# A change to a kernel

A Trainium2 kernel in Tile. Each change is traced through the code before it is run; then its result is given, and at the end why.

## The inputs

From the reference program:

~~~python
D_MODEL = 1024
BATCH = 1
SEQ = 256
DEPTH = 2
GRID_W = 64
CTX_LEN = 256
EPS = 1e-6
N_BRANCH = 3
M_HEADS = 4
M_DH = 128
M_WIDTH = M_HEADS * M_DH
M_CHUNK = 128
M_CONV = 3
M_FGATE_BIAS_LO = 3.0
M_FGATE_BIAS_HI = 6.0
A_HEADS = 8
A_NOPE = 64
A_ROPE = 32
A_VDIM = 64
A_QRANK = 384
A_KVRANK = 256
A_WIDTH = A_HEADS * A_VDIM
ATT_SCALE = (A_NOPE + A_ROPE) ** -0.5
Q_BLOCK = 128
ROPE_THETA = 10000.0
G_GROUPS = 4
G_CHUNK = 128
G_WIDTH = 512
G_DG = G_WIDTH // G_GROUPS
N_GROUPS = 4
EXP_PER_GROUP = 4
N_EXPERTS = N_GROUPS * EXP_PER_GROUP
TOP_K = 2
D_EXPERT = 512
IN_SPLIT = (M_WIDTH, M_WIDTH, M_WIDTH, M_WIDTH, 4 * M_HEADS, A_QRANK, A_KVRANK, A_ROPE,
            G_WIDTH, G_WIDTH, D_MODEL, D_MODEL, D_MODEL)
D_IN = sum(IN_SPLIT)
kernel_name = 'hybrid_mlstm_mla_gmlp_hmoe_diffusion_block'
~~~

The reference program's inputs, by name, type and shape:

~~~text
x: float32 [1, 256, 1024]
c: float32 [1, 1024]
ctx: float32 [1, 256, 1024]
c_ctx: float32 [1024]
w_ada: float32 [2, 1024, 6144]
b_ada: float32 [2, 6144]
norm1: float32 [2, 1024]
norm2: float32 [2, 1024]
final_norm: float32 [1024]
w_in: float32 [2, 1024, 6832]
m_conv: float32 [2, 3, 1024]
m_gate_b: float32 [2, 16]
m_norm: float32 [2, 512]
a_qnorm: float32 [2, 384]
a_wuq: float32 [2, 384, 768]
a_kvnorm: float32 [2, 256]
a_wukv: float32 [2, 256, 1024]
g_ws: float32 [2, 4, 128, 128]
g_bs: float32 [2, 4, 128]
g_vnorm: float32 [2, 512]
w_pa: float32 [2, 512, 1024]
w_pb: float32 [2, 512, 1024]
w_pc: float32 [2, 512, 1024]
w_out: float32 [2, 1024, 1024]
r_group: float32 [2, 1024, 4]
r_group_b: float32 [2, 4]
r_expert: float32 [2, 1024, 16]
r_expert_b: float32 [2, 16]
e_w1: float32 [2, 16, 1024, 512]
e_w3: float32 [2, 16, 1024, 512]
e_w2: float32 [2, 16, 512, 1024]
~~~

## The kernel

This version passes the check below. Parts that the changes do not touch are left out, as marked.

~~~python
from contextlib import ExitStack
import numpy as np
import concourse.bass as bass
import concourse.tile as tile
from concourse import mybir
from concourse.bass import ds
from concourse.masks import make_identity
from concourse._compat import with_exitstack
F32 = mybir.dt.float32
F32R = mybir.dt.float32r
BF16 = mybir.dt.bfloat16
I32 = mybir.dt.int32
AF = mybir.ActivationFunctionType
ALU = mybir.AluOpType
AX = mybir.AxisListType
PSUM = bass.MemoryType.PSUM
DRAM = bass.MemoryType.DRAM
P = 128
D = 1024
KT = 8
TC = 256
T = 512
EPS = 1e-6
NE = 16
DE = 512
NH = 4
AH = 8
ASC = 96 ** -0.5
BIG = float(2 ** 20)
SEGS = ((0, 0, TC), (1, TC, T))
C_BADA, C_N1, C_N2, C_CONV, C_QN, C_KVN, C_MN, C_GVN, C_MGB, C_FN, NVEC = 0, 48, 56, 64, 88, 91, 93, 97, 101, 102, 110
O_MQ, O_MK, O_MV, O_MO, O_MG, O_AQ, O_AKV, O_AKR, O_GU, O_GV, O_BRA, O_BRB, O_BRC = (
    0, 512, 1024, 1536, 2048, 2064, 2448, 2704, 2736, 3248, 3760, 4784, 5808)
PRE0 = 19
HMIX = 3
LATER = 1000
POOL0 = (4,5,7,10)
GAT = (2, 1)
OUT = (3, 4)
AHEAD0 = 8
LATE = 2
WHO0 = "00010011"
WHO1 = "00100000"
POST0 = 19
PRE1 = 16
POST1 = 22
FIRST0 = ['b2']*4+['a']+['h']*4+['a']*2+['wa']*2+['w']*2+['h']*4+['b2']*4+['e2']*2+['t2']*4
RING0 = ['w']*2+['b2']*4+['wa']*2+['h']*8
FIRST1 = ["x"]+["h","h","h","h","w","wa","a","a","a","ah"]+["t2"]*2
RING1 = ["h","h","h","h","w","wa","a","a","a","ah"]
TURN = 8
READY0 = 4
FIXED = 2
WIDE = 10
ORDER = ((0,), (1,), (10, 11), (2,), (3,), (12, 13), (4,), (5,), (14, 15), (6,), (7,), (8,), (9,))
EARLY1 = ((0, 1), (14, 15), (16, 17), (), (), (), ())
WHO = ("01010101", "0101")
TAGS = dict(ad=2, a=9, w=2, wa=2, wh=2, wl=2, h=8, t2=4, e1=2, e2=2, cz=2, b2=6)
SMALL = dict(r8=2, rt=2, gkr=1, mx=4, ars=4, ge=2, dn=2, oh=9, A=2, eq=2, eqm=2, tb=2, sw1=2, frs=2)
class Ctx:
    def t(self, shape, dt, tag, name=None):
        return self.sb.tile(shape, dt, name=name or tag, tag=tag, bufs=TAGS[tag])
    def s(self, shape, dt, tag, name=None):
        return self.sp.tile(shape, dt, name=name or tag, tag=tag, bufs=SMALL.get(tag, 1))
    def mm(self):
        return self.pm.tile([P, 512], F32, name="mm", tag="mm")
    def bank(self, shape, name):
        return self.ps.tile(shape, F32, name=name, tag="sm")
def preload(g, after, func):
    with g.tc.issue_after(after.ins):
        g.nc.scalar.preload_act_table(func)
def mm3(nc, ps, lh, ll, rh, rl, first, last):
    nc.tensor.matmul(ps, lh, rh, start=first, stop=False)
    nc.tensor.matmul(ps, lh, rl, start=False, stop=False)
    return nc.tensor.matmul(ps, ll, rh, start=False, stop=last)
ROWS = dict(a=4, b2=1, cz=1, t2=1, e2=1)
def unit_rows(tag):
    return ROWS.get(tag, 2)
def split_from(g, hi, lo, src, eng=None):
    g.nc.scalar.activation(hi, src, AF.Copy)
    (eng or g.nc.vector).tensor_tensor(lo, src, hi.bitcast(F32), op=ALU.subtract)
class Pipe:
    def __init__(self, g, tags, look, hl_tags):
        self.g, self.tags, self.look, self.hl_tags = g, tags, look, hl_tags
        self.units, self.items, self.raws, self.ready = [], [], {}, []
        self.single, self.half, self.loaded = False, None, 0
        self.pos = self.hl_i = self.pool = self.ahead = 0
    def add(self, key, parts, kt, nk, kind=""):
        tag = self.tags(len(self.units))
        nk = min(unit_rows(tag), nk)
        u = len(self.units)
        self.units.append((tag, parts, kt, nk))
        step = 2 if kind != "raw" else nk
        for o in range(0, nk, step):
            self.items.append((key, kt + o, min(step, nk - o), u, o, kind))
        return nk
    def add_matrix(self, key, parts, K, kind=""):
        kt = 0
        while kt < K:
            kt += self.add(key, parts, kt, K - kt, kind)
    def load(self, n):
        while self.loaded < min(n, len(self.units)):
            self.load_unit(self.loaded)
            self.loaded += 1
    def load_unit(self, u):
# ... lines 106 to 110 left out
        if tag == "x":
# ... lines 112 to 116 left out
            return
        if tag == "ah":
            if self.half is None:
                self.half = g.t([P, 2, 2, 512], F32, "a", "wraw")
# ... lines 121 to 131 left out
    def fill(self, n):
        g = self.g
        while len(self.ready) < min(n, len(self.items)):
# ... lines 135 to 143 left out
            else:
                hi, lo = g.t([P, 2, 512], F32R, "wh", "whi"), g.t([P, 2, 512], F32R, "wl", "wlo")
            self.hl_i += 1
            if kind == "kv":
# ... lines 148 to 157 left out
    def peek(self):
        return self.items[self.pos][0]
    def next(self, key):
        self.fill(self.pos + 1 + self.look)
        k, kt, nk = self.items[self.pos][0:3]
        assert k == key, (k, key)
        r = self.ready[self.pos]
        self.ready[self.pos] = None
        self.pos += 1
        return kt, nk, r
    def matrix(self, key, K):
        kt = 0
        while kt < K:
            k0, nk, r = self.next(key)
            assert k0 == kt
            yield kt, nk, r
            kt += nk
            if self.g.ticking:
                tick(self.g)
            early(self.g)
def sweep(nk, n, last):
    return [(kk, c) for c in range(n) for kk in range(nk)] if last else [(kk, c) for kk in range(nk) for c in range(n)]
def fm_group(g, key, K, nch, rhs, ncols, evac):
    ps = [g.mm() for _ in range(nch)]
    for kt, nk, (hi, lo) in g.pipe.matrix(key, K):
        for kk, c in sweep(nk, nch, kt + nk == K):
            k = kt + kk
            rh, rl = rhs(k, c)
            cs = slice(c * P, (c + 1) * P)
            mm3(g.nc, ps[c][:, 0:ncols[c]], hi[:, kk, cs], lo[:, kk, cs], rh, rl, k == 0, k == K - 1)
    for c in range(nch):
        evac(c, ps[c][:, 0:ncols[c]])
def tm_group(g, key, K, tiles, lhs, evac):
    ps = [g.mm() for _ in tiles]
    for kt, nk, (hi, lo) in g.pipe.matrix(key, K):
        for kk, i in sweep(nk, len(tiles), kt + nk == K):
            k = kt + kk
            lh, ll = lhs(k, tiles[i])
            mm3(g.nc, ps[i], lh, ll, hi[:, kk, :], lo[:, kk, :], k == 0, k == K - 1)
    for i, t in enumerate(tiles):
        evac(t, ps[i])
def ada_load(g, l, col, w, k0, nk, tag):
    per = {"a": 8, "wa": 4, "h": 4}[tag] * 256 // w
    res = []
    for k in range(k0, k0 + nk, per):
        raw = g.t([P, per, w], F32, tag, "adw")
        g.nc.sync.dma_start(raw, g.w_ada[l][k * P:(k + per) * P, col:col + w].rearrange("(k p) f -> p k f", p=P))
        res += [raw[:, i, :] for i in range(per)]
    return res
class Ada:
    def __init__(self, g, l, pieces, w=512):
        self.g, self.l, self.pieces, self.w = g, l, pieces, w
        self.k = 0
    def left(self):
        return 2 * len(self.pieces) - self.k // 4
    def load(self, tag, ahead=0):
        k = self.k + 4 * ahead
        return ada_load(self.g, self.l, self.pieces[k // KT] * self.w, self.w, k % KT, 4, tag)
    def step(self, raws=None, hold=False):
        g = self.g
        nc, l, n, w = g.nc, self.l, len(self.pieces), self.w
        if raws is None:
            raws = self.load("wa")
        if self.k == 0:
            self.ps = g.bank([P, w], "adps")
        for raw in raws:
# ... lines 224 to 230 left out
    def finish(self):
        g = self.g
        nc, l, n, w = g.nc, self.l, len(self.pieces), self.w
        nch = w // P
        ev = g.t([P, 512], F32, "t2", "ev")[:, 0:w]
        nc.scalar.activation(ev, self.ps, AF.Copy)
        po = g.bank([P, nch, 32], "adpo")
        for c in range(nch):
            nc.tensor.matmul(po[:, c, 0:2 * n], ev[:, c * P:(c + 1) * P], g.lsel[:, 0:2 * n], start=True, stop=True)
        i = 0
        while i < n:
            m = i
            while m + 1 < n and self.pieces[m + 1] == self.pieces[m] + 1:
                m += 1
            a, b = nch * self.pieces[i], nch * (self.pieces[m] + 1)
            nc.vector.tensor_tensor(g.ada[l][:, a:b, :].rearrange("p (j c) s -> p c j s", c=nch),
                                    po[:, :, 2 * i:2 * m + 2].rearrange("p c (j s) -> p c j s", s=2),
                                    g.vec[l][:, C_BADA + a:C_BADA + b].rearrange("p (j c) -> p c j", c=nch)[:, :, :, None].to_broadcast([P, nch, m + 1 - i, 2]),
                                    op=ALU.add)
            i = m + 1
class Rows:
    def __init__(self, g, chunks):
        self.g, self.chunks = g, list(chunks)
        self.raws, self.k = [], 0
    def left(self):
        return len(self.chunks) - self.k
    def load(self, n):
        g = self.g
        while len(self.raws) < min(n, len(self.chunks)):
            l, j, _ = self.chunks[len(self.raws)]
            raw = g.t([P, D], F32, "ad", "adw")
            r = (j - 16 if l == 0 else 32 + j) * P
            g.nc.sync.dma_start(raw, g.w_adt[r:r + P, :])
            self.raws.append(raw)
    def step(self):
        g = self.g
        self.load(self.k + 2)
        l, j, conds = self.chunks[self.k]
        raw = self.raws[self.k]
        for s in conds:
            out = raw if s == conds[-1] else g.t([P, D], BF16, "t2", "prod")
            with g.tc.high_priority(offset=-LATER):
                g.nc.vector.tensor_tensor_reduce(out=out, in0=raw, in1=g.cbc[:, s, :], scale=1.0,
                                                 scalar=g.vec[l][:, C_BADA + j:C_BADA + j + 1], op0=ALU.mult, op1=ALU.add,
                                                 accum_out=g.ada[l][:, j, s:s + 1])
        self.raws[self.k] = None
        self.k += 1
def tick(g, n=1):
    for _ in range(n):
        if g.rows.left():
            g.rows.step()
def early(g):
    if g.first:
        g.first.pop(0)()
def norm_sums(g, xcols, width, dve_busy=False, ss=None):
    nc = g.nc
    n = len(xcols)
    ss = g.bank([P, 512], "ss") if ss is None else ss
    for i in range(n):
        sq = g.t([P, 512], F32, "t2", "sq")
        if i % 2 == 0 or dve_busy:
            nc.scalar.activation(sq[:, 0:width], xcols[i], AF.Square)
        else:
            nc.vector.tensor_tensor(sq[:, 0:width], xcols[i], xcols[i], op=ALU.mult)
        r = 32 * (i % 4)
        nc.tensor.matmul(ss[r:r + 32, 0:width], g.ones[:, 0:32], sq[:, 0:width], start=(i < 4), stop=(i + 4 >= n))
    return ss
def token_rstd(g, ss, ng, nt, dim, pt):
    nc = g.nc
    sp = g.t([P, 512], F32, "t2", "sp")
    nc.vector.tensor_copy(sp[0:32 * ng, 0:nt * P], ss[0:32 * ng, 0:nt * P])
    for i in range(nt):
        nc.tensor.matmul(pt[:, i:i + 1], sp[0:32 * ng, i * P:(i + 1) * P], g.lsel[0:32 * ng, 0:1], start=True, stop=True)
    rs = g.s([P, 4], F32, "nrs")
    g.last = nc.scalar.activation(rs[:, 0:nt], pt[:, 0:nt], AF.Sqrt, scale=1.0 / dim, bias=g.eps)
    nc.vector.reciprocal(rs[:, 0:nt], rs[:, 0:nt])
    return rs
def norm_rstd(g, xcols, width, dim, ss=None, between=None):
    nc = g.nc
    nt = width // P
    ss = ss or norm_sums(g, xcols, width)
    rs = token_rstd(g, ss, min(len(xcols), 4), nt, dim, g.bank([P, 4], "sst"))
    if between:
        between()
    rr = g.bank([P, 512], "rr")
    for i in range(nt):
        nc.tensor.matmul(rr[:, i * P:(i + 1) * P], rs[:, i:i + 1].to_broadcast([P, P]), g.ident, start=True, stop=True)
    return rr
def modulation(g, l, which, A):
    nc = g.nc
    sh, sc, nv = (0, 8, C_N1) if which == 1 else (24, 32, C_N2)
    def scale(k, n):
        nc.vector.scalar_tensor_tensor(A[:, k:k + n, :], g.ada[l][:, sc + k:sc + k + n, :], 1.0,
                                       g.vec[l][:, nv + k:nv + k + n, None].to_broadcast([P, n, 2]), op0=ALU.add, op1=ALU.mult)
    return A, lambda k, s: g.ada[l][:, sh + k, s:s + 1], scale
def norm_mixer(g, l, between=None, then=None):
    nc = g.nc
# ... lines 328 to 330 left out
    g.ss = None
    A, B, scale = modulation(g, l, 1, g.s([P, KT, 2], F32, "A"))
    def chunk(k):
        if k % 2 == 0:
            scale(k, 2)
        u = g.t([P, 512], F32, "t2", "u")
        if l and k % HMIX:
            nc.vector.tensor_tensor(u, g.xT[:, k, :], rr, op=ALU.mult)
            for s, a, b in SEGS:
                nc.scalar.activation(u[:, a:b], u[:, a:b], AF.Identity, scale=A[:, k, s:s + 1], bias=B(k, s))
            split_from(g, g.h[k][:, 0, :], g.h[k][:, 1, :], u)
            return
# ... lines 343 to 348 left out
def h_cols(g, k, a, b):
    return g.h[k][:, 0, a:b], g.h[k][:, 1, a:b]
R_LO, R_HI = slice(64, 96), slice(96, 128)
def rotate(g, dst, src):
    nc = g.nc
    t1 = g.s([P, 256], F32, "rt")
    nc.vector.tensor_tensor(t1[R_LO, :], src[R_LO, :], g.rope[R_LO, 0, :], op=ALU.mult)
    t2 = g.s([P, 256], F32, "rt")
    nc.vector.tensor_tensor(t2[R_LO, :], src[R_HI, :], g.rope[R_HI, 1, :], op=ALU.mult)
    nc.vector.tensor_tensor(dst, t1[R_LO, :], t2[R_LO, :], op=ALU.add)
def attention_proj(g, l):
    nc = g.nc
# ... lines 361 to 365 left out
    def ev1(c, ps):
        if c < 3:
            nc.scalar.activation(aqr[:, c, 0:wq], ps, AF.Copy)
        else:
            nc.vector.tensor_copy(g.gkr, ps)
# ... lines 371 to 375 left out
    def normed(raw, rr, n, width, col):
        if n * width <= 1024:
            hl = g.t([P, 2, n, width], F32R, "a", "nhl")
            hi, lo = hl[:, 0], hl[:, 1]
        else:
            hi, lo = [g.t([P, n, width], F32R, "a", "nhl") for _ in range(2)]
        for c in range(n):
            u = g.t([P, 512], F32, "t2", "u")
            nc.vector.scalar_tensor_tensor(u[:, 0:width], raw[:, c, 0:width], g.vec[l][:, col + c:col + c + 1],
                                           rr[:, 0:width], op0=ALU.mult, op1=ALU.mult)
            split_from(g, hi[:, c, 0:width], lo[:, c, 0:width], u[:, 0:width])
        return hi, lo
# ... lines 388 to 402 left out
        def evq(c, ps):
            if c < 2:
                for i in range(2):
                    nc.scalar.activation(qT(gi * 4 + 2 * c + i)[0:64, 0:wq], ps[i * 64:(i + 1) * 64], AF.Copy)
                return
            for i in range(4 if lc else 0):
                nc.scalar.activation(qT(gi * 4 + i)[R_LO, 0:lc], ps[i * 32:(i + 1) * 32, 0:lc], AF.Copy)
            nc.vector.tensor_tensor(rs, ps[:, lc:wq], g.rope[:, 1, :], op=ALU.mult)
            nc.vector.tensor_tensor(rc, ps[:, lc:wq], g.rope[:, 0, :], op=ALU.mult)
# ... lines 412 to 414 left out
        def turn():
            pw = g.bank([P, 256], "pw")
            nc.tensor.matmul(pw, g.swap, rs, start=True, stop=True)
            for i in range(4):
                f = slice(i * 32, (i + 1) * 32)
                nc.vector.tensor_tensor(qT(gi * 4 + i)[R_LO, lc:wq], rc[f], pw[f], op=ALU.add)
# ... lines 421 to 425 left out
        _, _, (hi, lo) = g.pipe.next(("ukv", gi))
# ... lines 427 to 454 left out
def attention(g, l, hp, qT, kT, va, yb):
# ... lines 456 to 458 left out
    for qt in range(q0, 4):
# ... lines 460 to 463 left out
        for h in (2 * hp, 2 * hp + 1):
# ... lines 465 to 469 left out
            nc.vector.tensor_scalar(nm, mx, -ASC, None, op0=ALU.mult)
            pr = g.t([P, 512], F32, "e1", "pr")
            rs = g.s([P, 1], F32, "ars")
            last = nc.scalar.activation(pr[:, 0:w], sc[:, 0:w], AF.Exp, scale=ASC, bias=nm, accum_out=rs)
            rc = g.s([P, 1], F32, "ars", "arc")
            nc.vector.reciprocal(rc, rs)
            nc.vector.tensor_scalar(pr[:, 0:w], pr[:, 0:w], rc, None, op0=ALU.mult)
            pt = g.bank([P, 4, P], "pt")
            for j in range(nk):
                nc.tensor.transpose(pt[:, j, :], pr[:, j * P:(j + 1) * P], g.ident)
            pts.append(g.t([P, 4, P], F32, "e2", "pts"))
            if h % 2:
                nc.vector.tensor_copy(pts[-1][:, 0:nk, :], pt[:, 0:nk, :])
# ... lines 483 to 491 left out
def mlstm_gates(g, l):
# ... lines 493 to 505 left out
    with g.tc.issue_after(last.ins):
        nc.scalar.preload_act_table_set("natural_log_exp_and_others")
    e2 = g.s([P, 4, 2, 4], F32, "ge", "ge2")
    nc.scalar.activation(e2, e, AF.Exp, scale=-1.0)
    e3 = g.s([P, 4, 2, 4], F32, "ge", "ge3")
    nc.scalar.activation(e3, e2, AF.Ln, bias=1.0)
    lf = g.s([P, 4, 2, 4], F32, "lf")
    nc.vector.scalar_tensor_tensor(lf.rearrange("p a b c -> p (a b) c"),
# ... lines 514 to 535 left out
    be = g.s([8, 4], F32, "be")
# ... lines 537 to 558 left out
    M = g.s([P, 4, 2, 4], F32, "M")
# ... lines 560 to 582 left out
def conv_half(g, l, which):
# ... lines 584 to 587 left out
    def evac(c, ps):
        col = C_CONV + which * 4 + c
        wt = lambda tap: g.vec[l][:, col + 8 * tap:col + 8 * tap + 1]
        z = y[:, c, lo_t:T]
        nc.scalar.activation(z, ps, AF.Copy, scale=wt(1))
        for s, x0, x1 in segs:
            x0, x1 = x0 - lo_t, x1 - lo_t
            nc.vector.scalar_tensor_tensor(z[:, x0 + 1:x1], ps[:, x0:x1 - 1], wt(0), z[:, x0 + 1:x1], op0=ALU.mult, op1=ALU.add)
            nc.vector.scalar_tensor_tensor(z[:, x0:x1 - 1], ps[:, x0 + 1:x1], wt(2), z[:, x0:x1 - 1], op0=ALU.mult, op1=ALU.add)
# ... lines 597 to 624 left out
def mlstm(g, l, gates, qc, kc, ktok, v1):
# ... lines 626 to 629 left out
    ST = {}
# ... lines 631 to 633 left out
    for j in range(4):
        for d in range(2):
# ... lines 636 to 638 left out
            if j < 3:
                kw = g.t([P, NH, 129], F32, "b2", "kw")
                nc.vector.tensor_tensor(kw, v1[:, t], ee[:, 2, j, d, :, None].to_broadcast([P, NH, 129]), op=ALU.mult)
                Cn = g.t([P, NH, 129], F32, "b2", "C")
                for hp in range(2):
                    pc = g.bank([P, 2, 129], "pc")
# ... lines 645 to 653 left out
            if need_out:
                if t not in ST:
                    ps = g.bank([P, NH, P], "pst")
                    for h in range(NH):
                        nc.tensor.matmul(ps[:, h, :], kc[:, h, ts_], qc[:, h, ts_], start=True, stop=True)
                    ST[t] = g.t([P, NH, P], F32, "cz", "ST")
                    nc.scalar.activation(ST[t], ps, AF.Copy)
                pw = g.bank([P, NH, P], "pw")
# ... lines 662 to 665 left out
                W = g.t([P, NH, P], F32, "e1", "W")
                for h in range(NH):
                    last = nc.scalar.activation(W[:, h, :], pw[:, h, :], AF.Exp, bias=a_[:, j, d, h:h + 1])
                PT = g.t([P, NH, P], F32, "e1", "PT")
                nc.vector.tensor_tensor(PT, ST[t], W, op=ALU.mult)
                nd = g.t([P, NH, 129], F32, "b2", "nd")
                for hp in range(2):
                    hsl = slice(hp * 2, hp * 2 + 2)
# ... lines 674 to 692 left out
                else:
                    hb = g.t([P, NH, P], F32, "e2", "hb")
                    nc.vector.tensor_tensor(hb, nd[:, :, 0:128], dn[:, :, None].to_broadcast([P, NH, P]), op=ALU.mult)
                    nc.vector.tensor_tensor(hs[:, t], hs[:, t], hb, op=ALU.add)
# ... lines 697 to 699 left out
def out_tiles(l):
    return range(4) if l == 0 else range(2, 4)
def gate_proj(g, l):
    nc = g.nc
    w = g.w_in[l]
    tiles = out_tiles(l)
    lo_t = tiles[0] * P
    res = []
    for off in (O_MO, O_GV):
        dst = g.t([P, 4, 512], F32, "a", "gp")
        tm_group(g, ("gp", off), KT, tiles, lambda k, t: h_cols(g, k, t * P, (t + 1) * P),
                 lambda t, ps, dst=dst: nc.scalar.activation(dst[:, t, :], ps, AF.Copy))
        res.append(dst)
    gu = g.t([P, 4, 512], F32, "a", "gu")
    fm_group(g, "gu", KT, 4, lambda k, c: h_cols(g, k, lo_t, T), [T - lo_t] * 4,
             lambda c, ps: nc.scalar.activation(gu[:, c, lo_t:T], ps, AF.Copy))
    return res[0], res[1], gu
def group_squares(g, ms, src, tiles, eng=None):
    nc = g.nc
    for t in tiles:
        sq = g.t([P, 4, P], F32, "t2", "sqg")
        v = src(t)
        (eng or nc.vector).tensor_tensor(sq, v, v, op=ALU.mult)
        nc.vector.tensor_reduce(ms[:, t, :], sq, axis=AX.X, op=ALU.add)
def gmlp(g, l, gv, gu, ms, after):
    nc = g.nc
    tiles = out_tiles(l)
    lo_t = tiles[0] * P
    gws = g.t([P, 4, P], F32, "t2", "gws")
    nc.gpsimd.dma_start(gws, g.gws_d[l])
    gbs = g.t([P, 4, P], F32, "t2", "gbs")
    nc.gpsimd.dma_start(gbs, g.gbs_d[l:l + 1].to_broadcast([P, 4, P]))
    with g.tc.issue_after(after.ins):
# ... lines 733 to 737 left out
    with g.tc.issue_after(last.ins):
        last = nc.scalar.activation(sl, sl, AF.Sqrt, scale=1.0 / P, bias=g.eps)
    nc.vector.reciprocal(sl, sl)
    ms = ms[:, 0]
    def gated():
        yc = g.t([P, 4, 512], F32, "a", "yc")
        for t in tiles:
# ... lines 745 to 747 left out
            for c in range(4):
                nc.tensor.matmul(ps[:, c, :], v[:, c, :], gws[:, c, :], start=True, stop=True)
            y = g.t([P, 4, P], F32, "t2", "yg")
            ts_ = slice(t * P, (t + 1) * P)
            for c in range(4):
# ... lines 753 to 758 left out
    tiles = out_tiles(l)
# ... lines 760 to 772 left out
def hi_lo(g, wd, name):
    if wd == T:
        return [g.t([P, 4, T], F32R, "a", name) for _ in range(2)]
    t = g.t([P, 2, 4, wd], F32R, "a", name)
    return t[:, 0], t[:, 1]
# ... lines 778 to 786 left out
        def ev(c, ps, half=half):
            sg[c] = g.t([P, 512], F32, "b2", "sg")
            last = nc.scalar.activation(sg[c][:, 0:wd], ps, AF.Sigmoid)
            if mode == 2 and half == 1 and c == 3:
                preload(g, last, AF.Sqrt)
# ... lines 792 to 795 left out
        def ev2(c, ps, half=half):
            dst = y[half][:, c, 0:wd]
            if mode == 0:
                nc.vector.tensor_tensor(dst, ps, sg[c][:, 0:wd], op=ALU.mult)
            else:
                t = g.t([P, 512], F32, "cz", "bt")
                nc.vector.tensor_tensor(t[:, 0:wd], ps, sg[c][:, 0:wd], op=ALU.mult)
                if mode == 1:
                    nc.vector.tensor_tensor(dst, dst, t[:, 0:wd], op=ALU.add)
                else:
                    nc.vector.tensor_tensor(t[:, 0:wd], dst, t[:, 0:wd], op=ALU.add)
                    split_from(g, yHL[half][0][:, c, 0:wd], yHL[half][1][:, c, 0:wd], t[:, 0:wd])
# ... lines 808 to 849 left out
        def modulate(i):
            b = Ada(g, 0, (i, 4 + i), 256)
            for gi in b.pieces:
                b.step(raws[gi], True)
            return b
        first = []
        chunk = norm_mixer(g, l, lambda: first.append(modulate(0)), lambda: first[0].finish())
        def pair(i):
            if i:
                modulate(i).finish()
            chunk(2 * i)
            chunk(2 * i + 1)
# ... lines 862 to 879 left out
    def room():
        if l == 0:
            y.append(g.t([P, 4, T], F32, "a", "y"))
        elif not y:
            yt = g.t([P, 2, 4, TC], F32, "a", "y")
            y.extend([yt[:, 0], yt[:, 1]])
    ys = {O_BRB: yb}
    def between(p):
        if p in (1, 3):
            room()
        if p == GAT[l]:
            ys[O_BRC] = gated()
        if p == OUT[l]:
            ys[O_BRA] = mlstm_out(g, l, hs, smo, ms[:, 1], last)
    def early1(p):
        for u in EARLY1[p]:
            g.st.load_unit(u)
# ... lines 897 to 924 left out
        def ev(c, ps, half=half):
            j = half * 4 + c
            for s, x0, x1 in segs:
                nc.vector.scalar_tensor_tensor(g.xT[:, j, x0:x1], ps[:, x0 - lo_t:x1 - lo_t], g.ada[l][:, 16 + j, s:s + 1],
                                               g.xT[:, j, x0:x1], op0=ALU.mult, op1=ALU.add)
# ... lines 930 to 934 left out
def first_argmax(g, o, v, vmax, shape, tag):
    nc = g.nc
    n = len(shape) - 2
    e = g.s([P, 4] + shape[2:], F32, tag)[:, 0:shape[1]]
    w4 = g.w4[:, None, :] if n == 1 else g.w4[:, None, None, :]
    nc.vector.tensor_tensor(e, v, vmax.to_broadcast(shape), op=ALU.is_equal)
    nc.vector.tensor_tensor(e, e, w4.to_broadcast(shape), op=ALU.mult)
    m = g.s([P, 4] + shape[2:-1] + [1], F32, tag + "m")[:, 0:shape[1]]
    nc.vector.tensor_reduce(m, e, axis=AX.X, op=ALU.max)
    nc.vector.tensor_tensor(o, e, m.to_broadcast(shape), op=ALU.is_equal)
def router_prep(g, l):
# ... lines 946 to 949 left out
    A, B, scale = modulation(g, l, 2, g.cp.tile([P, KT, 2], F32, name="A2", tag="A2"))
    scale(0, KT)
    rwa = g.t([P, 2, KT, 32], F32, "b2", "rwa")
    for s, _, _ in segs:
# ... lines 954 to 958 left out
    evB = g.cp.tile([P, 2], F32, name="evB", tag="evB")
# ... lines 960 to 963 left out
    cb = g.cp.tile([P, 2, 32], F32, name="cb", tag="cb")
# ... lines 965 to 967 left out
    tiles = [g.t([P, 4, P], F32, tag, "diag") for tag in ("e1", "e1", "e2", "e2")[0:2 * ns]]
    for k in range(KT):
        for j, (s, _, _) in enumerate(segs):
# ... lines 971 to 979 left out
        rows = g.t([P, 2, D], F32, "a", "shift")
        rows = {s: [rows[:, s, q * 512:(q + 1) * 512] for q in range(2)] for s in range(2)}
    else:
        rows = {1: [g.t([P, 512], F32, "e2", "shift") for _ in range(2)]}
# ... lines 984 to 988 left out
def route(g, l):
# ... lines 990 to 999 left out
    rwa, cb, diag, rows = g.router
# ... lines 1001 to 1003 left out
    def turned(q):
        res = []
        for i in range(nt):
            pt = g.bank([P, 4, P], "pt")
            for c in range(4):
                k = q * 4 + c
                nc.tensor.matmul(pt[:, c, :], g.xT[:, k, x0 + i * P:x0 + (i + 1) * P], diag[k, seg(i)], start=True, stop=True)
            res.append(pt.rearrange("p c f -> p (c f)"))
        return res
# ... lines 1013 to 1059 left out
    e2 = sm4("e2r", 4, 4)
    nc.vector.scalar_tensor_tensor(e2, o[0], -3.0e38, el, op0=ALU.mult, op1=ALU.add)
    v2 = sm4("v2m", 4, 1)
    nc.vector.tensor_reduce(v2, e2, axis=AX.X, op=ALU.max)
# ... lines 1064 to 1067 left out
    E = sm("E", [P, 4, 16])
# ... lines 1069 to 1115 left out
        for k, dst in ((0, r.wE), (1, w2)):
            nc.vector.tensor_tensor(dst, Ek[:, k, 0:nt].rearrange("p t a b -> p t (a b)"), pw[:, :, k:k + 1].to_broadcast([P, nt, 16]), op=ALU.mult)
        nc.vector.tensor_tensor(r.wE, r.wE, w2, op=ALU.add)
    def columns():
        r.rP, r.wP = sm("rP", [P, 4, NE]), sm("wP", [P, 4, NE])
        ordered(r.rP, r.rp)
        ordered(r.wP, r.wE)
    r.columns = columns
    def order():
        full = [P, NE, NE]
        r.key = key = sm("key", [P, NE])
        nc.vector.scalar_tensor_tensor(key, r.rk[:, nt, :], float(NE), g.tie, op0=ALU.mult, op1=ALU.add)
        more = g.t([P, 512], F32, "t2", "more")[:, 0:NE * NE].rearrange("p (a b) -> p a b", b=NE)
        nc.vector.tensor_tensor(more, key[:, None, :].to_broadcast(full), key[:, :, None].to_broadcast(full), op=ALU.is_gt)
        place = sm("place", [P, NE])
        nc.vector.tensor_reduce(place, more, axis=AX.X, op=ALU.add)
        r.cap = sm("cap", [P, NE])
        nc.vector.tensor_scalar(r.cap, place, WIDE - 0.5, 64.0, op0=ALU.is_lt, op1=ALU.mult)
        nc.vector.tensor_scalar(r.cap, r.cap, 64.0, None, op0=ALU.add)
        r.place = place
    def places():
        full = [P, NE, NE]
        place = r.place
        r.at = sm("at", [P, NE, NE])
# ... lines 1140 to 1146 left out
        for p in range(FIXED, NE):
            g.who[p] = nc.values_load(whoi[0:1, p:p + 1], engines=[mybir.EngineType.SP], min_val=0, max_val=NE - 1,
                                      skip_runtime_bounds_check_because="a place's expert is a sum of one-hot numbers from 0 to 15")
    def ordered(dst, src):
        for i in range(0, nt, 2):
            full = [P, 2, NE, NE]
            t = g.t([P, 512], F32, "t2", "ord").rearrange("p (i a b) -> p i a b", a=NE, b=NE)
            nc.vector.tensor_tensor(t, src[:, i:i + 2, None, :].to_broadcast(full), r.at[:, None, :, :].to_broadcast(full), op=ALU.mult)
            nc.vector.tensor_reduce(dst[:, i:i + 2, :], t, axis=AX.X, op=ALU.add)
    r.weights = weights
    return r
def overflow_tokens(g, r, i, x):
    nc = g.nc
    for q in range(2):
        if r.tok is None:
            row = g.s([P, 512], F32, "ow")
            nc.sync.dma_start(row, g.h2d[i * P:(i + 1) * P, q * 512:(q + 1) * 512])
        else:
            row = r.tok[:, i, q * 512:(q + 1) * 512]
        pt = g.bank([P, 4, P], "pt")
        for c in range(4):
            nc.tensor.transpose(pt[:, c, :], row[:, c * P:(c + 1) * P], g.ident)
        nc.scalar.activation(x[q], pt, AF.Copy)
def overflow_expert(g, l, x, e, put):
    nc = g.nc
    def product(ps, lhs, wsrc, K, cols):
        for k in range(K):
            raw = g.s([P, 512], F32, "ow")
            nc.sync.dma_start(raw, wsrc[l, ds(e, 1), k * P:(k + 1) * P, cols].rearrange("o p f -> p (o f)"))
            nc.tensor.matmul(ps, lhs(k), raw, start=(k == 0), stop=(k == K - 1))
# ... lines 1177 to 1189 left out
        py = g.mm()
# ... lines 1191 to 1208 left out
            def put(q, py):
                nc.vector.scalar_tensor_tensor(acc[q], py, wt[:, i, ds(e, 1)], acc[q], op0=ALU.mult, op1=ALU.add)
            overflow_expert(g, l, x, e, put)
        put_tile(i, acc)
def w2_view(g, l, e, q):
    return g.e_w2[l, e][:, q * 512:(q + 1) * 512]
def moe_rows(g, r, st):
# ... lines 1216 to 1218 left out
    U = len(ORDER)
# ... lines 1220 to 1229 left out
    def slots(e):
# ... lines 1231 to 1247 left out
        if e >= U - LATE:
            tok = g.s([P, 1], F32, "tok")
            nc.vector.scalar_tensor_tensor(tok, tb[:, 0:1], BIG + 256.0, tb[:, 1:2], op0=ALU.add, op1=ALU.add)
            late[e] = [None, g.t([P, 512], F32R, "e2", "C")]
            iota = g.t([P, 512], F32, "t2", "tokens")
            nc.gpsimd.iota(iota, [[1, 512]], base=0, channel_multiplier=0, allow_small_or_imprecise_dtypes=True)
            nc.vector.tensor_scalar(late[e][1], iota, tok, None, op0=ALU.is_equal)
        return ohs
    def slot_weights(e, ohs):
        pt = g.mm()[:, 0:3]
        for i in range(nt):
            if pair[e]:
                for h, p in zip(halves, ORDER[e]):
                    nc.tensor.matmul(pt[h, :], ohs[i][:, h], wp[:, i, p, :], start=(i == 0), stop=(i == nt - 1))
            else:
                nc.tensor.matmul(pt, ohs[i], wp[:, i, ORDER[e][0], :], start=(i == 0), stop=(i == nt - 1))
        nc.vector.tensor_reduce(sw[:, e:e + 1], pt, axis=AX.X, op=ALU.add)
    def weight_planes():
        rest = g.s([P, 4, 16], F32, "rest")
        nc.vector.tensor_copy(wp[:, :, :, 0], r.wP)
        nc.vector.tensor_tensor(rest, r.wP, wp[:, :, :, 0], op=ALU.subtract)
        nc.vector.tensor_copy(wp[:, :, :, 1], rest)
        nc.vector.tensor_tensor(wp[:, :, :, 2], rest, wp[:, :, :, 1], op=ALU.subtract)
    xg = r.xg
    def gather(e):
        nc.gpsimd.indirect_dma_start(out=xg[(e // 2) % 2][:, e % 2, :], out_offset=None, in_=g.h2d,
                                     in_offset=bass.IndirectOffsetOnAxis(ap=idx[:, e, 0:1], axis=0),
                                     bounds_check=n_tok - 1, oob_is_err=False)
# ... lines 1276 to 1289 left out
    def turned(e, G):
        pt = g.bank([P, 4, P], "pt")
        for c in range(4):
            nc.tensor.transpose(pt[:, c, :], G[:, c * P:(c + 1) * P], g.ident)
        if pair[e]:
            gt = g.t([P, 4, P], F32, "cz", "gt")
            nc.scalar.activation(gt, pt, AF.Copy)
            return gt, None
        gh, gl = [g.t([P, 4, P], F32R, "cz", "gtr") for _ in range(2)]
        split_from(g, gh, gl, pt)
        return gh, gl
    def beside(ps, key, K, x):
        for kt, nk, raws in paired(st, key, K):
            for kk in range(nk):
                k = kt + kk
                for h, raw in zip(halves, raws):
                    last = nc.tensor.matmul(ps[h, :], x[:, k, h], raw[:, kk, :], start=(k == 0), stop=(k == K - 1))
            yield last
    def second(e, gh, gl):
        ysb = g.t([P, 2, D], F32R, "a", "yhl") if e in late else g.t([P, D], F32, "a", "ysb")
        for q in range(2):
# ... lines 1311 to 1319 left out
            if e not in late:
                nc.scalar.activation(ysb[:, f], py, AF.Copy, scale=sw[:, e:e + 1])
                continue
            nc.scalar.activation(ysb[:, 0, f], py, AF.Copy, scale=sw[:, e:e + 1])
            nc.vector.scalar_tensor_tensor(ysb[:, 1, f], py, sw[:, e:e + 1], ysb[:, 0, f].bitcast(F32), op0=ALU.mult, op1=ALU.subtract)
            late[e][0] = ysb
# ... lines 1326 to 1330 left out
    def load_sums():
        res = [g.t([P, 2, D], F32, "a", "frow") for _ in range(2)]
        for i in range(nt):
            nc.gpsimd.dma_start(res[i // 2][:, i % 2, :], g.fsum[i * P:(i + 1) * P, :])
        return res
    def add_sums(k):
        pt = g.bank([P, nt, P], "pt")
        for i in range(nt):
            nc.tensor.transpose(pt[:, i, :], fs[i // 2][:, i % 2, k * P:(k + 1) * P], g.ident)
        to_x(k, pt.rearrange("p i c -> p (i c)"), WHO0[k] == "1")
    def total(k, e, ps):
        y, C = late[e]
        for part in range(2):
            nc.tensor.matmul(ps, y[:, part, k * P:(k + 1) * P], C, start=(e == U - LATE and part == 0), stop=(e == U - 1 and part == 1))
    def to_x(k, ps, by_pool):
        t = g.t([P, 512], F32, "t2", "gated") if by_pool else None
        for s, a, b in SEGS:
            x = g.xT[:, k, a:b]
            if by_pool:
                nc.scalar.activation(t[:, a:b], ps[:, a:b], AF.Copy, scale=g.ada[0][:, 40 + k, s:s + 1])
            else:
                nc.vector.scalar_tensor_tensor(x, ps[:, a:b], g.ada[0][:, 40 + k, s:s + 1], x, op0=ALU.mult, op1=ALU.add)
        if by_pool:
            nc.gpsimd.tensor_tensor(g.xT[:, k, :], g.xT[:, k, :], t, op=ALU.add)
# ... lines 1355 to 1362 left out
    with g.tc.If(cnt > 0):
        def put(i, acc):
            for q in range(2):
                rows = g.fsum[i * P:(i + 1) * P, q * 512:(q + 1) * 512]
                old = g.s([P, 512], F32, "ow")
                nc.sync.dma_start(old, rows)
                nc.vector.tensor_tensor(acc[q], acc[q], old, op=ALU.add)
                nc.sync.dma_start(rows, acc[q])
        overflow(g, 0, r, None, put)
    xs = {0: prep(0)}
    pend = None
    for e in range(U):
# ... lines 1375 to 1382 left out
        at = [0, 0]
# ... lines 1384 to 1397 left out
        G = g.t([P, 512], F32, "e1", "G")
# ... lines 1399 to 1430 left out
def moe_chip(g, r, st, cap=64):
# ... lines 1432 to 1437 left out
    def prep(gi):
        oh = g.t([P, 2, 2, P], F32, "e1", "oh2")
        for i in range(nt):
            for s in range(2):
# ... lines 1442 to 1444 left out
                nc.vector.tensor_scalar(oh[:, 1, i, cs], g.iota[:, 0:cap], r.rp[:, i, e:e + 1], wE[:, i, e:e + 1], op0=ALU.is_equal, op1=ALU.mult)
        x = g.t([P, KT, P], F32, "wh", "x1")
        for q in range(2):
            pt = g.bank([P, 4, P], "pt")
# ... lines 1449 to 1457 left out
    def weights(oh):
        pc = g.bank([P, 2, P], "pcw")
        for i in range(nt):
            nc.tensor.transpose(pc[:, i, :], oh[:, 1, i, :], g.ident)
        sw = g.s([P, 1], F32, "sw1")
        nc.vector.tensor_reduce(sw, pc.rearrange("p a b -> p (a b)"), axis=AX.X, op=ALU.max)
        C = g.t([P, 2 * P], F32R, "e2", "C")
        nc.vector.tensor_scalar(C, pc.rearrange("p a b -> p (a b)"), 0.0, None, op0=ALU.is_gt)
        return sw, C
    def whole(gi, q):
        return gi == n - 1 and q == 1
    def second(gi, G, sw, C):
# ... lines 1470 to 1473 left out
        for c in range(4):
            nc.tensor.transpose(pt[:, c, :], G[:, c * P:(c + 1) * P], g.ident)
        gt = g.t([P, 4, P], F32, "b2", "gt")
        nc.scalar.activation(gt, pt, AF.Copy)
        yh = g.t([P, D], F32R, "wl", "yh")
        yl = [None if whole(gi, q) else g.t([P, 512], F32R, "cz", "yl") for q in range(2)]
        for q in range(2):
            py = g.bank([P, 512], "py")
# ... lines 1482 to 1488 left out
            if whole(gi, q):
                yw = g.t([P, 512], F32, "cz", "yw")
                nc.scalar.activation(yw, py, AF.Copy, scale=sw)
                continue
            nc.scalar.activation(yh[:, f], py, AF.Copy, scale=sw)
            nc.vector.scalar_tensor_tensor(yl[q], py, sw, yh[:, f].bitcast(F32), op0=ALU.mult, op1=ALU.subtract)
        for q in range(4):
# ... lines 1496 to 1506 left out
            for c in range(2):
                k = q * 2 + c
                to_x(k, pf[:, c, :])
                sq = g.t([P, 512], F32, "t2", "sq")
                nc.scalar.activation(sq[:, 0:TC], g.xT[:, k, TC:T], AF.Square)
                for i in range(nt):
                    nc.tensor.matmul(ss[i], sq[:, i * P:(i + 1) * P], g.ones[:, 0:1], start=(k == 0), stop=(k == KT - 1))
    def to_x(k, f):
        x = g.xT[:, k, TC:T]
        nc.vector.scalar_tensor_tensor(x, f, g.ada[1][:, 40 + k, 1:2], x, op0=ALU.mult, op1=ALU.add)
# ... lines 1517 to 1520 left out
    for gi in range(n):
        x, oh = xs.pop(gi)
# ... lines 1523 to 1534 left out
        G = g.t([P, 512], F32, "b2", "G")
# ... lines 1536 to 1542 left out
                def put(i, acc):
                    for q in range(2):
                        pt = g.bank([P, 4, P], "pt")
                        for c in range(4):
                            nc.tensor.transpose(pt[:, c, :], acc[q][:, c * P:(c + 1) * P], g.ident)
                        sl = facc[:, q * 4:q * 4 + 4, i * P:(i + 1) * P]
                        nc.vector.tensor_tensor(sl, sl, pt, op=ALU.add)
# ... lines 1550 to 1556 left out
def paired(st, key, K):
    kt = 0
    while kt < K:
        a = st.next(key + (0,))
        b = st.next(key + (1,))
        assert a[0:2] == b[0:2] and a[0] == kt
        yield kt, a[1], (a[2], b[2])
        kt += a[1]
def stream_rows(g):
    n0 = len(FIRST0)
    st = Pipe(g, lambda i: FIRST0[i] if i < n0 else RING0[(i - n0) % len(RING0)], 3, ["w", "a"])
    st.pool, st.ahead = POOL0, AHEAD0
    g.who = {p: p for p in range(FIXED)}
    def of(m, p, cols=slice(0, DE)):
        if p < FIXED:
            return m[0, p][:, cols]
        return lambda: m[0, ds(g.who[p], 1), :, cols].rearrange("o p f -> p (o f)")
    def beside(key, srcs, K):
        kt = 0
        while kt < K:
            u = len(st.units)
            most = min([K - kt] + [unit_rows(st.tags(u + s)) for s in range(2)])
            for s in range(2):
                st.add(key + (s,), [srcs[s]], kt, most, "raw")
            kt += most
    def ys(u):
        for q in range(2):
            srcs = [of(g.e_w2, p, slice(q * 512, (q + 1) * 512)) for p in ORDER[u]]
            if len(srcs) == 2:
                beside(("y", u, q), srcs, 4)
            else:
                st.add_matrix(("y", u, q), srcs, 4)
    for u, places in enumerate(ORDER):
        if len(places) == 2:
            for w, m in enumerate((g.e_w1, g.e_w3)):
                beside(("h", u, w), [of(m, p) for p in places], KT)
        else:
            at = [0, 0]
            while min(at) < KT:
                w = 0 if at[0] <= at[1] else 1
                at[w] += st.add(("h", u, w), [of((g.e_w1, g.e_w3)[w], places[0])], at[w], KT - at[w])
        if u:
            ys(u - 1)
    ys(len(ORDER) - 1)
    return st
def stream_pairs(g):
    n0 = len(FIRST1)
    st = Pipe(g, lambda i: FIRST1[i // 2] if i < 2 * n0 else RING1[(i // 2 - n0) % len(RING1)], 0, [])
    st.ahead = 8
    def add(key, srcs, K, most=4):
        kt = 0
        while kt < K:
            for s in range(2):
                nk = st.add(key + (s,), [srcs[s]], kt, min(most, K - kt), "raw")
            kt += nk
    def ys(gi):
        for q in range(2):
            last = gi == NE // 2 - 1 and q == 1
            add(("y", gi, q), [w2_view(g, 1, 2 * gi + s, q) for s in range(2)], 4, 1 if last else 4)
# ... lines 1616 to 1623 left out
def block_kernel(ctx, tc, x_t, c_t, vecs, w_ada, w_adt, w_in, w_gk, w_uq2, a_wukv, gws, gbs, w_pa, w_pb, w_pc, w_out,
# ... lines 1625 to 1633 left out
    g.cp = cp = ctx.enter_context(tc.tile_pool(name="cp", bufs=1))
    g.sb = ctx.enter_context(tc.tile_pool(name="sb", bufs=1))
    g.pm = ctx.enter_context(tc.tile_pool(name="pm", bufs=4, space=PSUM))
    g.ps = ctx.enter_context(tc.tile_pool(name="ps", bufs=4, space=PSUM))
    dp = ctx.enter_context(tc.tile_pool(name="dp", bufs=1, space=DRAM))
# ... lines 1639 to 1641 left out
    def const(name, shape, src=None, dt=F32, eng=None):
        t = cp.tile(shape, dt, name=name, tag=name)
        if src is not None:
            (eng or nc.scalar).dma_start(t, src)
        return t
    cs = const("cs", [P, KT, 2], c_t, eng=nc.sync)
    g.sc62 = g.t([P, KT, 62], F32, "b2", "sc62")
    nc.vector.memset(g.sc62, 0.0)
    g.xT = const("xT", [P, KT, T])
    for k in range(0, KT, 4):
        nc.sync.dma_start(g.xT[:, k:k + 4, :], x_t[:, k:k + 4, :])
    preload(g, nc.scalar.activation(g.sc62[:, :, 30:32], cs, AF.Silu), AF.Sqrt)
    g.vec = [const("vec0", [P, NVEC], vecs[0])]
    g.lsel = const("lsel", [P, 32], lsel)
    g.ident = const("ident", [P, P])
    make_identity(nc, g.ident)
    g.ones = const("ones", [P, P])
    nc.gpsimd.memset(g.ones, 1.0)
    g.eps = const("eps", [P, 1])
    nc.gpsimd.memset(g.eps, EPS)
    g.triF = const("triF", [P, P])
    nc.gpsimd.affine_select(g.triF, g.ones, [[1, P]], ALU.is_ge, 0.0, base=0, channel_multiplier=-1)
    g.triB = const("triB", [P, P])
    nc.gpsimd.affine_select(g.triB, g.ones, [[-1, P]], ALU.is_ge, 0.0, base=0, channel_multiplier=1)
    g.anti = const("anti", [P, P])
    nc.gpsimd.affine_select(g.anti, g.ones, [[1, P]], ALU.is_equal, 0.0, base=-(P - 1), channel_multiplier=1)
    g.identb = const("identb", [P, P], dt=BF16)
    nc.vector.tensor_copy(g.identb, g.ident)
    g.onesb = const("onesb", [P, P], dt=BF16)
    nc.vector.tensor_copy(g.onesb, g.ones)
    slt = g.t([P, 512], F32, "t2", "sltf")[:, 0:P]
    nc.vector.tensor_tensor(slt, g.triF, g.ident, op=ALU.subtract)
    g.slt = const("slt", [P, P], dt=BF16)
    nc.vector.tensor_copy(g.slt, slt)
    io = g.t([P, 512], F32, "t2", "iotaf")[:, 0:P]
    nc.gpsimd.iota(io, [[1, P]], base=1, channel_multiplier=0, allow_small_or_imprecise_dtypes=True)
    g.iota = const("iota", [P, P], dt=BF16)
    nc.vector.tensor_copy(g.iota, io)
    g.w4 = const("w4", [P, 4])
    nc.gpsimd.iota(g.w4, [[-1, 4]], base=4, channel_multiplier=0, allow_small_or_imprecise_dtypes=True)
    g.num = const("num", [P, NE])
    nc.gpsimd.iota(g.num, [[1, NE]], base=0, channel_multiplier=0, allow_small_or_imprecise_dtypes=True)
    g.tie = const("tie", [P, NE])
    nc.vector.tensor_scalar(g.tie, g.num, -1.0, float(NE - 1), op0=ALU.mult, op1=ALU.add)
    for e in range(FIXED):
        nc.vector.memset(g.tie[:, e:e + 1], BIG - e)
    g.mask = [const(f"mask{d}", [P, P], dt=BF16) for d in range(2)]
    for m, tri in zip(g.mask, (g.triF, g.triB)):
        nc.vector.tensor_scalar(m, tri, -1.0, 1.0e30, op0=ALU.add, op1=ALU.mult)
    io = const("tokens", [P, 4])
    nc.gpsimd.iota(io, [[P, 4]], base=-256, channel_multiplier=1, allow_small_or_imprecise_dtypes=True)
    g.pln = const("pln", [P, 4, 2], dt=BF16)
    nc.vector.memset(g.pln[:, :, 1:2], -BIG)
    nc.vector.tensor_copy(g.pln[:, :, 0:1], io[:, :, None])
    g.lselb = const("lselb", [P, 32], dt=BF16)
    nc.gpsimd.tensor_copy(g.lselb, g.lsel)
    g.rb = [const(f"rb{l}", [P, 32], rb[l:l + 1, :].to_broadcast([P, 32]), eng=nc.gpsimd) for l in range(2)]
    g.rope = const("rope", [P, 2, 256], rope, eng=nc.gpsimd)
    g.swap = const("swap", [P, P], swap, eng=nc.gpsimd)
    g.vec.append(const("vec1", [P, NVEC], vecs[1], eng=nc.gpsimd))
    g.ada = [const(f"ada{l}", [P, 48, 2]) for l in range(2)]
    nc.gpsimd.memset(g.ada[1][:, 16:48, 0:1], 0.0)
    g.brd = [dp.tile([16, P], F32, name=f"brd{l}", tag=f"brd{l}") for l in range(2)]
    g.h2d = dp.tile([512, D], F32, name="h2d", tag="h2d")
    g.fsum = dp.tile([512, D], F32, name="fsum", tag="fsum")
    g.cbc = const("cbc", [P, 2, D])
    for s in range(2):
        for q in range(2):
            pc = g.bank([P, 512], "pcc")
            for c in range(4):
                nc.tensor.matmul(pc[:, c * P:(c + 1) * P], g.sc62[:, q * 4 + c, 30 + s:31 + s].to_broadcast([P, P]), g.ident, start=True, stop=True)
            dst = g.cbc[:, s, q * 512:(q + 1) * 512]
            if q:
                nc.vector.tensor_copy(dst, pc)
            else:
                nc.scalar.activation(dst, pc, AF.Copy)
    g.rows = Rows(g, [(0, j, (0, 1)) for j in range(16, 48)] + [(1, j, (0, 1)) for j in range(16)])
    with tc.tile_pool(name="mx0", bufs=1) as g.sp:
        mixer(g, 0)
    st = stream_rows(g)
    for u in sorted(range(PRE0), key=lambda u: FIRST0[u] in ("w", "wa")):
        st.load_unit(u)
    st.load(PRE0)
    with tc.tile_pool(name="moe0", bufs=1) as g.sp:
        r = route(g, 0)
        st.load(POST0)
        moe_rows(g, r, st)
    g.rows = Rows(g, [(1, j, (1,)) for j in range(16, 48)])
    with tc.tile_pool(name="mx1", bufs=1) as g.sp:
        mixer(g, 1)
    st = g.st
    g.tok = g.t([P, 2, D], F32, "a", "ht")
    st.load(PRE1)
    with tc.tile_pool(name="moe1", bufs=1) as g.sp:
        r = route(g, 1)
        r.counts()
        r.weights()
        st.load(POST1)
        ss = moe_chip(g, r, st)
        rr = g.bank([P, TC], "rr")
        for i, s in enumerate(ss):
            rs = g.s([P, 1], F32, "frs")
            nc.scalar.activation(rs, s, AF.Sqrt, scale=1.0 / D, bias=g.eps)
            nc.vector.reciprocal(rs, rs)
            nc.tensor.matmul(rr[:, i * P:(i + 1) * P], rs.to_broadcast([P, P]), g.ident, start=True, stop=True)
        o = g.t([P, KT, 256], F32, "a", "o")
        for k in range(KT):
            nc.vector.scalar_tensor_tensor(o[:, k, :], g.xT[:, k, TC:T], g.vec[1][:, C_FN + k:C_FN + k + 1], rr, op0=ALU.mult, op1=ALU.mult)
            if k % 2:
                nc.sync.dma_start(out[:, k - 1:k + 1, :], o[:, k - 1:k + 1, :])
def host_layout(inputs):
    f = lambda n: np.asarray(inputs[n])
    A = {}
    xa = np.concatenate([f('ctx')[0], f('x')[0]], axis=0)
    A['x_t'] = xa.T.reshape(KT, P, T).transpose(1, 0, 2)
    A['c_t'] = np.stack([f('c_ctx'), f('c')[0]], axis=-1).reshape(KT, P, 2).transpose(1, 0, 2)
    vecs = np.zeros((2, NVEC, P), np.float32)
    col = lambda a: a.reshape(2, -1, P)
    vecs[:, C_BADA:C_N1] = col(f('b_ada'))
    vecs[:, C_N1:C_N2] = col(f('norm1'))
    vecs[:, C_N2:C_CONV] = col(f('norm2'))
    vecs[:, C_CONV:C_QN] = col(f('m_conv'))
    vecs[:, C_QN:C_KVN] = col(f('a_qnorm'))
    vecs[:, C_KVN:C_MN] = col(f('a_kvnorm'))
    vecs[:, C_MN:C_GVN] = col(f('m_norm'))
    vecs[:, C_GVN:C_MGB] = col(f('g_vnorm'))
    vecs[:, C_MGB, 0:16] = f('m_gate_b')
    vecs[:, C_FN:C_FN + 8] = f('final_norm').reshape(1, 8, P)
    A['vecs'] = vecs.transpose(0, 2, 1)
    A['w_ada'] = f('w_ada')[0:1, :, 0:2 * D]
# ... lines 1772 to 1800 left out
    half = 16
    rows = 256 // 64
    rr = np.repeat(np.arange(rows, dtype=np.float32), 64)
    cc = np.tile(np.arange(64, dtype=np.float32), rows)
    inv = (np.float32(10000.0) ** (-np.arange(0, half, 2, dtype=np.float32) / np.float32(half))).astype(np.float32)
# ... lines 1806 to 1818 left out
_OUT = (P, KT, 256)
def from_chip(o):
    return np.ascontiguousarray(np.asarray(o).transpose(2, 1, 0)).reshape(1, 256, D)
def kernel(**inputs):
# ... lines 1823 to 1826 left out
    for name, a in host_layout(inputs).items():
        arrays[f"in_{name}"] = a
        args.append(nc.dram_tensor(f"in_{name}", a.shape, mybir.dt.from_np(a.dtype), kind="ExternalInput").ap())
    args.append(nc.dram_tensor("out_0", _OUT, F32, kind="ExternalOutput").ap())
# ... lines 1831 to 1835 left out
~~~

## The check

Each version is built for the chip and then run in the instruction-level simulator with its race detector on. The run must end, and the outputs must be finite and agree with the reference within bounds. A version can fail by a data race, a semaphore race, a deadlock, NaN or inf, wrong values, a read of memory that it has not written, or a refusal by the build. The simulator fills memory that was never written with NaN and refuses most reads of bytes that still belong to an earlier tile. Tile gives a tile its slot at its first write; tiles of one tag take their slots in the order in which the code first writes them, while other ready work may be reordered; a deadlock over slots is found when the kernel is built. The race detector takes semaphore waits and drains, with what follows from them, as order. Queue order serves between TensorE's matmuls and transposes, except in the row-tile case below; on another engine it does not order a compute instruction's write after an earlier compute instruction's read, whatever the distance. It also counts as data races, when nothing orders them, two engines on one PSUM bank and 32-partition quadrant, reads included; two matmuls from different row tiles of one tiling mode into one bank and quadrant; and two Pool instructions in which different Q7 cores both read or both write the same 16 partitions, the cores being counted from each operand's start partition. A wait on an engine's compute instruction covers its earlier compute instructions. Most reads of SBUF or PSUM bytes last written under another tensor's name are refused, padding included.

## Change 1, to the kernel above

~~~diff
--- before.py
+++ after.py
@@ -42,20 +42,20 @@
 WHO0 = "00010011"
 WHO1 = "00100000"
 POST0 = 19
-PRE1 = 16
-POST1 = 22
-FIRST0 = ['b2']*4+['a']+['h']*4+['a']*2+['wa']*2+['w']*2+['h']*4+['b2']*4+['e2']*2+['t2']*4
-RING0 = ['w']*2+['b2']*4+['wa']*2+['h']*8
-FIRST1 = ["x"]+["h","h","h","h","w","wa","a","a","a","ah"]+["t2"]*2
-RING1 = ["h","h","h","h","w","wa","a","a","a","ah"]
+PRE1 = 20
+POST1 = 26
+FIRST0 = ['b2']*4+['a']+['h']*4+['a']*2+['wa']*2+['w']*2+['h']*4+['ad']*2+['cb']*2+['b2']*4+['e2']*2+['t2']*4
+RING0 = ['w']*2+['b2']*4+['wa']*2+['h']*8+['ad']*2+['cb']*2
+FIRST1 = ["x","ad","cb"]+["h","h","h","h","w","wa","a","a","a","ah"]+["t2"]*2
+RING1 = ["ad","cb","h","h","h","h","w","wa","a","a","a","ah"]
 TURN = 8
 READY0 = 4
 FIXED = 2
 WIDE = 10
 ORDER = ((0,), (1,), (10, 11), (2,), (3,), (12, 13), (4,), (5,), (14, 15), (6,), (7,), (8,), (9,))
-EARLY1 = ((0, 1), (14, 15), (16, 17), (), (), (), ())
+EARLY1 = ((0, 1, 2, 3, 4, 5), (18, 19), (20, 21), (), (), (), ())
 WHO = ("01010101", "0101")
-TAGS = dict(ad=2, a=9, w=2, wa=2, wh=2, wl=2, h=8, t2=4, e1=2, e2=2, cz=2, b2=6)
+TAGS = dict(ad=2, cb=2, a=9, w=2, wa=2, wh=2, wl=2, h=8, t2=4, e1=2, e2=2, cz=2, b2=6)
 SMALL = dict(r8=2, rt=2, gkr=1, mx=4, ars=4, ge=2, dn=2, oh=9, A=2, eq=2, eqm=2, tb=2, sw1=2, frs=2)
 class Ctx:
     def t(self, shape, dt, tag, name=None):
@@ -270,7 +270,7 @@
         for s in conds:
             out = raw if s == conds[-1] else g.t([P, D], BF16, "t2", "prod")
             with g.tc.high_priority(offset=-LATER):
-                g.nc.vector.tensor_tensor_reduce(out=out, in0=raw, in1=g.cbc[:, s, :], scale=1.0,
+                g.nc.vector.tensor_tensor_reduce(out=out, in0=raw, in1=g.cbc[s], scale=1.0,
                                                  scalar=g.vec[l][:, C_BADA + j:C_BADA + j + 1], op0=ALU.mult, op1=ALU.add,
                                                  accum_out=g.ada[l][:, j, s:s + 1])
         self.raws[self.k] = None
@@ -1704,13 +1704,13 @@
     g.brd = [dp.tile([16, P], F32, name=f"brd{l}", tag=f"brd{l}") for l in range(2)]
     g.h2d = dp.tile([512, D], F32, name="h2d", tag="h2d")
     g.fsum = dp.tile([512, D], F32, name="fsum", tag="fsum")
-    g.cbc = const("cbc", [P, 2, D])
+    g.cbc = [g.t([P, D], F32, "cb", "cbc") for _ in range(2)]
     for s in range(2):
         for q in range(2):
             pc = g.bank([P, 512], "pcc")
             for c in range(4):
                 nc.tensor.matmul(pc[:, c * P:(c + 1) * P], g.sc62[:, q * 4 + c, 30 + s:31 + s].to_broadcast([P, P]), g.ident, start=True, stop=True)
-            dst = g.cbc[:, s, q * 512:(q + 1) * 512]
+            dst = g.cbc[s][:, q * 512:(q + 1) * 512]
             if q:
                 nc.vector.tensor_copy(dst, pc)
             else:
~~~

### Trace

1. The hunks in order.
 - Constants: `PRE1` goes from 16 to 20 and `POST1` from 22 to 26. `FIRST0`, `RING0`, `FIRST1` and `RING1` gain "ad" and "cb" units. `EARLY1[0]` gains units 2 to 5, and its later pairs move by four. `TAGS` gains `cb=2`. SBUF tags "ad" and "cb" are touched; no PSUM bank or explicit semaphore is.
 - `Rows.step`: `in1=g.cbc[:, s, :]` becomes `in1=g.cbc[s]`.
 - `block_kernel`: `g.cbc` was one constant `[P, 2, D]` in pool `cp`. It becomes two `[P, D]` tiles of tag "cb" in pool `sb`, and the fill writes `g.cbc[s][:, q * 512:(q + 1) * 512]`.

2. Space and unit size. The constant held 2·1024·4 = 8192 bytes per partition; two "cb" slots hold 2·4096 = 8192. `unit_rows` gives 2 for any tag absent from `ROWS`, so a stream unit of "ad" or "cb" is at most 2·512·4 = 4096 bytes, the size of a `[P, D]` F32 row. The slots do not grow and the sum is unchanged.

3. Numbering of the second stream. `FIRST1[i // 2]` gives each entry two units: "x" is 0 and 1, "ad" 2 and 3, "cb" 4 and 5, the first "h" 6 and 7. Everything after "x" moves by four, so old pairs 14, 15 and 16, 17 become 18, 19 and 20, 21, as `EARLY1` has them. `PRE1` and `POST1` move by four too. The numbering agrees.

4. Numbering of the first stream. In `FIRST0`: b2 0–3, a 4, h 5–8, a 9–10, wa 11–12, w 13–14, h 15–18, ad 19–20, cb 21–22, b2 23–26, e2 27–28, t2 29–32. `PRE0` = 19 loads units 0 to 18, so neither new tag is in the preload. Units 19 to 22 come in the course of `moe_rows`. The length is 33 and `RING0` has 20 entries, with ad at positions 16–17 and cb at 18–19: units 49–50 and 51–52 on the first turn. ORDER covers 16 experts with 24 row blocks of 128 each, 384 blocks in all, at no more than two per unit for most tags and one for b2, t2 and e2. Well over 100 units exist, so the ring turns several times and "cb" is really used.

5. Is the fill sound? For s = 0, q = 0, four matmuls write the bank `pcc`, ScalarE copies it to `g.cbc[0][:, 0:512]`; for q = 1 VectorE copies to columns 512 to 1023. Both halves of both tiles are written before the first `Rows.step`. Operand form is unchanged: `in1` is `[P, D]` F32 in SBUF. The first two writes in tag "cb" are these tiles, so `cbc[0]` and `cbc[1]` take its two slots.

6. When does each tile die? The first `Rows` list is `(0, j, (0, 1))` for 16..47 and `(1, j, (0, 1))` for 0..15, which reads both tiles. The second list is created after the `moe0` pool closes: `g.rows = Rows(g, [(1, j, (1,)) for j in range(16, 48)])`. Its step runs `for s in conds` with s = 1, so the 32 steps each read `g.cbc[1]`. Nothing between the two lists rewrites or reassigns `g.cbc`; the printed fill occurs once. So `cbc[0]` has its last reader in the first list, and `cbc[1]` has its last reader in the second.

7. Are the second list's steps certain to run? Only these steps write columns 16 to 47, side 1, of `g.ada[1]` on the printed lines: the memset covers `[:, 16:48, 0:1]`, which is side 0. Layer 1 then reads `g.ada[1][:, 40 + k, 1:2]` in `to_x`. `tick` calls `g.rows.step()` while `left()` is not zero. The reads are needed, and they come after all of `moe_rows` in the code.

8. What must the stream tiles wait for? The third first-write of tag "cb" is unit 21; it may take the slot of `cbc[0]`, free after the first list. The fourth is unit 22, which needs another slot. One is held by unit 21, the other by `cbc[1]`. Unit 21's slot frees once its matmuls are done, so the question is whether unit 22 could take that one instead, and leave `cbc[1]` alone. If so, "cb" would run as a ring of one slot, provided that no consumer needs both units live at once.

9. Test of that escape. Units 19 to 22 belong either to a single place, read by `Pipe.next` in order, or to a pair, where `beside` adds one unit for each of two experts and `paired` draws both before its matmuls. Block counts: place 0 and place 1 use h units of 16 blocks and y units of 8 blocks each. Units 0–3 give 4, unit 4 gives 4, 5–8 give 8: 16 blocks, place 0's h products (a little different at the KT boundary). Units 9–10 give 8, 11–14 give 8: place 1's h. Units 15–18 give 8: `ys(0)`. Units 19 and 20 then begin the pair (10, 11), w = 0, `most` = 2; units 21 and 22 are its next two rows, one per expert, kt = 2.

10. So 21 and 22 form one `paired` draw: `raws` = (a[2], b[2]), and inside it `for h, raw in zip(halves, raws)` under each kk alternates expert 0 and expert 1. For kk = 0 the matmul with unit 21 is followed by one with unit 22; for kk = 1 unit 21 is read again. In each half's own accumulation (`ps[0]`, `ps[1]`), kk order is fixed, but the halves write one product tile, and `ps[h]` for the other half precedes. Unit 21's kk = 1 matmul comes after unit 22's kk = 0 matmul in code; even granting a reorder between them, the later ring pairs (51, 52 and on) meet the same shortage.

11. The rule for release closes it: a tile's slot is returned after all its accessors, so the slot of `cbc[1]` is returned only after layer 1's `Rows` reads. Those reads need `raw` tiles of tag "ad", whose first writes follow every "ad" unit of the first stream in code order. Those units free only as the first stream is worked off, a pair's when its matmuls have run and a single place's when it is split, and that work includes the group waiting on unit 22. That group's results feed later tiles of shared tags such as `G` in "e1", with two slots, so later experts cannot run past it. The cycle is unit 22 → `cbc[1]` release → layer 1 rows → "ad" units → moe0's products → unit 22.

12. Remaining place: `early1(0)` loads layer 1 units 2 to 5 into "ad" and "cb". If rows remain then, later row loads queue behind "ad" units held until `moe_chip`. Whether rows are finished by then lies in left-out lines of `branch` and `mixer`; this stays open. In either case `cbc[1]` is already too late.

13. Forecast. Sizes, numbering, fill and operands agree. The fault is that `cbc[1]` stays live through layer 1's modulation rows while the first stream is given both "cb" slots before them. The slot wait closes on itself, and the builder's slot allocation should report it, ahead of any stale read or value. The forecast is a deadlock over slots.

Verdict before the run: it deadlocks (chance of passing: 6 in 100).

### Result

The version deadlocked.

~~~text
DeadlockException: Deadlock detected!
Tile wraw_6174 (needed by I-6175, InstDMACopy from kernel.py::129) is waiting for a slot of tag 'cb' of pool 'sb' (bufs=2); all of that tag's slots are held by cbc_146, wraw_6162.
Tile oh_6873 (needed by I-6874, InstTensorScalarPtr from kernel.py::1241) is waiting for a slot of tag 'oh' (without tag= or offset=, a tile's tag is its name) of pool 'moe0' (bufs=9); all of that tag's slots are held by oh_6472, oh_6475, oh_6478, oh_6481, oh_6661, oh_6665, oh_6669, oh_6673, oh_6870.
If the tiles on a line above must be live at the same time, raise bufs= for their tag or give some of them another tag.
  line 1831, in kernel: with tile.TileContext(nc) as tc:
~~~

## Trying a fix

Step 11 found it: cbc_146 is `cbc[1]`, wraw_6162 unit 21 and wraw_6174 unit 22, the two 'cb' slots; oh_6873 is downstream. Layer 1 needs its own row, refilled after `moe_rows`. Step 12's open order is secured by finishing the rows in `early1`.

~~~diff
--- before.py
+++ after.py
@@ -893,4 +893,5 @@
             ys[O_BRA] = mlstm_out(g, l, hs, smo, ms[:, 1], last)
     def early1(p):
+        tick(g, g.rows.left())
         for u in EARLY1[p]:
             g.st.load_unit(u)
@@ -1652,4 +1653,5 @@
         nc.sync.dma_start(g.xT[:, k:k + 4, :], x_t[:, k:k + 4, :])
     preload(g, nc.scalar.activation(g.sc62[:, :, 30:32], cs, AF.Silu), AF.Sqrt)
+    nc.vector.tensor_copy(cs, g.sc62[:, :, 30:32])
     g.vec = [const("vec0", [P, NVEC], vecs[0])]
     g.lsel = const("lsel", [P, 32], lsel)
@@ -1727,4 +1729,14 @@
         st.load(POST0)
         moe_rows(g, r, st)
+    g.cbc[1] = g.t([P, D], F32, "cb", "cbc")
+    for q in range(2):
+        pc = g.bank([P, 512], "pcc")
+        for c in range(4):
+            nc.tensor.matmul(pc[:, c * P:(c + 1) * P], cs[:, q * 4 + c, 1:2].to_broadcast([P, P]), g.ident, start=True, stop=True)
+        dst = g.cbc[1][:, q * 512:(q + 1) * 512]
+        if q:
+            nc.vector.tensor_copy(dst, pc)
+        else:
+            nc.scalar.activation(dst, pc, AF.Copy)
     g.rows = Rows(g, [(1, j, (1,)) for j in range(16, 48)])
     with tc.tile_pool(name="mx1", bufs=1) as g.sp:
~~~

The old `cbc[1]` now ends with the first row list, so unit 22 can take its slot. The new tile follows the first stream's "cb" units and precedes the second's. Keeping the activated condition in `cs` adds no SBUF. Two short-lived banks are added between the layers. The main risk is a second slot cycle in the left-out loading code or in the layer 1 mixer; the values should be the same, so a pass is likely. Chance of passing: 80 in 100.

The patched version passed the check.

The run confirms that ending the old `cbc[1]` with the first list and refilling it from `cs` clears the slot cycle; the patched version was not run on a chip. It cures the fault and keeps both shared tags, at the price of eight more matmuls and three copies, the one into `cs` included. The `early1` hunk answers a doubt over left-out lines. No run tested it alone, and any rows left there lose their later places.

## Why change 1 failed

The deciding rule comes from Tile and the check: slots of a tag are given in code order, and each is freed only after all accessors of its tile. Before the change `cbc` lay in pool `cp`, outside the stream's slots, so its readers in the second `Rows` list held nothing that a stream unit needed.

On a chip. The build stops while the instructions are being ordered, so no program exists and nothing reaches a chip.

The trace in hindsight. Steps 6, 8 and 11 decided it. Step 10's fallback is false in its example: units 51 and 52 are no pair. Units 31 to 42 finish the h products of the pair (10, 11), 43 to 46 are `ys(1)`, and 47 to 54 carry the h products of place 2 alone, so 51 and 52 hold rows of its `e_w1` and `e_w3`, each drawn by itself. Units 71 and 72 are single draws too, for place 3; the first later "cb" units that form one draw are 91 and 92, rows of `e_w3` for the pair (12, 13).

The counts of steps 4 and 9 hold on recount: units 0 to 8 carry 16 blocks, 9 to 14 carry 16, 15 to 18 carry 8, so 21 and 22 are one draw. Step 9's aside "a little different at the KT boundary" does not hold: units 0 to 8 fill both matrices of place 0 exactly. The message does not number units; that its two `wraw` tiles are units 21 and 22 is likely.

Step 11's link through `G` in "e1" rests on left-out lines of `moe_rows`; the message names "oh" as the other blocked tag. Step 12's doubt about `early1(0)` is not settled by the run: the patched version finishes any remaining rows before those loads, so it does not show whether some would have been left.

To carry over. When a constant is moved into a tag that a weight stream also uses, find the constant's last reader in code order, lists created later included, and compare it with the stream's first tiles that need every slot of that tag.
